# Two-layer decoder: FFN, biased self-attention, memory cross-attention, second FFN

A Trainium2 kernel in raw Bass, and a series of changes to it. Each change is traced through the code, then its result is given.

The kernel runs two layers of four normalised stages: an FFN, self-attention with caches, cross-attention to a memory, and a second FFN. SP loads weights into two ring slots; ACT cuts each into a high part `w_hi`, DVE cuts the remainder `w_lo`, and PE sums three products of the high and low parts of weights and activations in PSUM. The 544 tokens are handled as two halves of 272, each filling part of one bank, so that `update_half` can renormalise and add one half while PE still works on the other. Normalisation factors are found by PE column sums, an ACT square root and a DVE reciprocal, then spread over a bank by PE. No order is implicit between engines: counting semaphores such as `chunk_done`, `u_lo_ready`, `y_ready` and `y_spread` order every reuse of a bank or slot.

## The inputs

The reference program's inputs, by name, type and shape:

~~~text
x_prompt: float32 [1, 512, 1024]
x_sample: float32 [1, 32, 1024]
mem_prompt: float32 [1, 256, 1024]
cache_a_k: float32 [2, 1, 512, 8, 64]
cache_a_v: float32 [2, 1, 512, 8, 64]
cache_b_k: float32 [2, 1, 512, 4, 2, 64]
cache_b_v: float32 [2, 1, 512, 4, 128]
cache_mem_k: float32 [2, 1, 256, 4, 128]
cache_mem_v: float32 [2, 1, 256, 4, 128]
norm_g: float32 [2, 8, 1024]
w_ffn_gu: float32 [2, 2, 1024, 5632]
w_ffn_dn: float32 [2, 2, 2816, 1024]
w_in: float32 [2, 1024, 3072]
rel_bias: float32 [2, 8, 257]
diff_lambda: float32 [2, 4, 64]
subln_g: float32 [2, 128]
w_out: float32 [2, 1024, 1024]
mem_norm_g: float32 [2, 1024]
w_cq: float32 [2, 1024, 512]
w_ckv: float32 [2, 1024, 1024]
w_co: float32 [2, 512, 1024]
~~~

## The kernel

This version passes the check below. Parts that the changes do not touch are left out, as marked.

~~~python
import math
import numpy as np
import concourse.bass as bass
import concourse.mybir as mybir
F32 = mybir.dt.float32
F32R = mybir.dt.float32r
ACT = mybir.ActivationFunctionType
ALU = mybir.AluOpType
AX = mybir.AxisListType
DEPTH, D, DFF = 2, 1024, 2816
SEQ, SAMPLE, NMEM, PAST = 512, 32, 256, 512
T = SEQ + SAMPLE
H = T // 2
KD = D // 128
KF = DFF // 128
NT = SEQ // 128
TABW = 640
EPS = 1e-6
MASKED = -1e30
SLOPES = [2.0 ** (-8.0 * (h + 1) / 4) for h in range(4)]
LAM_INIT = [0.8 - 0.6 * math.exp(-0.3 * n) for n in range(DEPTH)]
GU, DN, IN, OUT, CKV, CQ, CO = 22, 8, 12, 4, 4, 2, 2
AT_IN = GU + DN
AT_OUT = AT_IN + IN
AT_CKV = AT_OUT + OUT
AT_CQ = AT_CKV + CKV
AT_CO = AT_CQ + CQ
AT_FFN = [0, AT_CO + CO]
PAIRS = AT_FFN[1] + GU + DN
DNB = KF // 2
GROUPS = (0, 128, 144)
R_BANK = 6
FFN_PIECES = [(m, None) for m in range(7)] + [(7, 0), (7, 1)]
OUT_PIECES = [(m, None) for m in range(8)]
CO_PIECES = [(m, None) for m in range(4)] + [(m, 0) for m in range(4, 8)] + [(m, 1) for m in range(4, 8)]
PIECES = (FFN_PIECES, OUT_PIECES, CO_PIECES, FFN_PIECES)
Y_AT = [sum(len(p) for p in PIECES[:n]) for n in range(5)]
S_AT = [sum(len(p) - 1 for p in PIECES[:n]) for n in range(5)]
def y_count(l, st, p):
    return l * Y_AT[4] + Y_AT[st] + p + 1
def s_count(l, st, p):
    return l * S_AT[4] + S_AT[st] + max(p, 1)
def piece_of(st, m, half):
    return PIECES[st].index((m, half))
def half_of(half):
    return slice(0, T) if half is None else slice(half * H, half * H + H)
def rows_of(i):
    return 128 if i < NT else SAMPLE
def keys_of(unit):
    if unit["kind"] == "C":
        return NMEM
    return 128 * (unit["i"] + 1) if unit["i"] < NT else PAST + SAMPLE
# ... lines 53 to 59 left out
    def use(kind, **more):
        it = {"use": kind, "slot": n["slot"], **more}
        n["slot"] += 1
        slot_users.append(it)
        return it
# ... lines 65 to 120 left out
OWN, CROSS, TOTAL, OWN_COUNT, SLOT_USERS, UNITS = schedule()
def build(nc, x_prompt, x_sample, mem_prompt, cache_a_k, cache_a_v, cache_b_k, cache_b_v,
# ... lines 123 to 127 left out
    def place(name, shape, dtype=F32, offset=None):
        size = int(np.prod(shape[1:])) * 4
        if offset is None:
            offset = at[0]
            at[0] += (size + 31) // 32 * 32
        return nc.alloc_sbuf_tensor_at(name, shape, dtype, offset=offset)
# ... lines 134 to 213 left out
    SQ = (sq_gu, sq_in, sq_cq, sq_gu)
# ... lines 215 to 225 left out
    psum = nc.alloc_psum_tensor("psum", [128, 8, 512], F32)
    flat = psum[:, :, :].rearrange("p b n -> p (b n)")
    rev_dram = nc.dram_tensor("bias_rev_dram", [16, 768], F32, kind="Internal").ap()
    tab_dram = nc.dram_tensor("bias_tab_dram", [16, 128, TABW], F32, kind="Internal").ap()
    def sem(name):
        return nc.alloc_semaphore(name)
# ... lines 232 to 271 left out
    def two(tile):
        return tile.rearrange("p (b n) -> p b n", b=2)
    def tile_of(tensor, k):
        if isinstance(k, int):
            return tensor[:, k, :]
        return tensor[:, bass.ds(k, 1), :].rearrange("p o n -> p (o n)")
    def banks(b, n=H):
        return psum[:, b:b + 2, 0:n]
    def slot_ap(slot, rows, n, start=0):
        return flat[0:rows, slot * 1024 + start:slot * 1024 + start + n]
# ... lines 282 to 288 left out
    def w_blocks(ring, slot, n=8):
        return ring[:, slot, 0:n * 128]
    def slot_free(index, l):
        it = SLOT_USERS[index]
        if it["use"] == "cache":
            return cache_kept, l * TOTAL["cache"] + it["cache"] + 1
        if it["use"] == "out":
            return split_lo, l * TOTAL["split"] + it["split"] + 1
        if it["of"]["kind"] == "C":
            return expd, l * TOTAL["expd"] + it["expd"] + 1
        return biased, l * TOTAL["biased"] + it["biased"] + 1
    def in_bank(g, m):
        return 6 if (g, m) == (0, 2) else 2 * (m % 2)
    CQ_BANK = (0, 2, 4, 2)
    def probs_at(it):
        return probs[:, it["place"], :] if it["place"] < 4 else square[:, it["place"] - 4, :]
    def settled(engine):
        engine.sem_inc(passed)
# ... lines 307 to 312 left out
        def load(pair, slot, src, first=False, n=8):
            if not first:
                sp.wait_ge(w_hi_ready, 2 * pair + slot - 1)
                sp.wait_ge(w_lo_ready, 2 * pair + slot - 1)
                settled(sp)
            blocks = w_blocks(w_raw, slot, n).rearrange("p (k n) -> p k n", k=src.shape[1])
            sp.dma_start(blocks, src).then_inc(w_loaded[slot], 16)
        def ffn(l, f):
            base = l * PAIRS + AT_FFN[f]
            gu, dn = w_gu_v[2 * l + f], w_dn_v[2 * l + f]
            if f:
                for s in range(2):
                    load(base, s, gu[:, :, s * DFF:s * DFF + 128])
            with sp.Fori(1, GU) as j:
                for s in range(2):
                    load(base + j, s, gu[:, :, bass.ds(j * 128 + s * DFF, 128)])
            with sp.Fori(0, DN) as m:
                for s in range(2):
                    load(base + GU + m, s, dn[:, s * DNB:(s + 1) * DNB, bass.ds(m * 128, 128)], n=DNB)
        def pair(base, w, j):
            for s in range(2):
                load(base + j, s, w[:, :, bass.ds(j * 256 + s * 128, 128)])
        def tiles(base, w, pairs, start=0):
            with sp.Fori(start, pairs) as j:
                pair(base, w, j)
        k_cache = [fl(cache_a_k), fl2(cache_b_k)]
        v_cache = [fl(cache_a_v), fl(cache_b_v)]
        def load_cache_keys(l, g, k):
            index = g * 4 + k
            if index >= 2:
                sp.wait_ge(slot_ready, l * TOTAL["slot"] + cache_slot[index - 2] + 1)
            sp.dma_start(kc_nat[:, k % 2, :], k_cache[g][l][bass.ds(k * 128, 128), :]
                           ).then_inc(kc_loaded[k % 2], 16)
        def load_table(l, h):
            if h >= 2:
                sp.wait_ge(biased, l * TOTAL["biased"] + (h - 1) * (NT + 1))
            sp.dma_start(table[:, h % 2, :], tab_dram[l * 8 + h]).then_inc(tab_loaded[h % 2], 16)
# ... lines 350 to 422 left out
        def store_keys(l, g, prompt, sample):
            pool.wait_ge(nat_kept, l * 32 + g * 16 + 8)
            settled(pool)
            pool.dma_start(prompt[l].rearrange("(i p) n -> p i n", p=128), k_nat[:, 0:NT, :]).then_inc(k_stored, 16)
            settled(pool)
            pool.dma_start(sample[l], k_nat[0:SAMPLE, NT, :]).then_inc(k_stored, 16)
        def store_values(l, g, prompt, sample):
            pool.wait_ge(nat_kept, l * 32 + g * 16 + 16)
            settled(pool)
            pool.dma_start(prompt[l].rearrange("(i p) n -> p i n", p=128),
                           v_nat[:, 0:NT, g * 512:(g + 1) * 512]).then_inc(v_stored, 16)
            settled(pool)
            pool.dma_start(sample[l], v_nat[0:SAMPLE, NT, g * 512:(g + 1) * 512]).then_inc(v_stored, 16)
        def pad_query(l, it):
            u, (side, place_) = it["of"], it["pad"]
            part = slice(64 * side, 64 * side + 64)
            tile = u["h"] // 2 if u["kind"] == "A" else 8 + u["h"]
            rows = rows_of(u["i"])
            if it["pad_free"] is not None:
                pool.wait_ge(slot_ready, l * TOTAL["slot"] + it["pad_free"] + 1)
                settled(pool)
            pool.tensor_copy(q_pad[part, side, place_, 0:rows], qk[part, tile, u["i"] * 128:u["i"] * 128 + rows]
                             ).then_inc(q_padded, 1)
# ... lines 446 to 469 left out
    def _(pe):
        def turn(out, src):
            rows = src.shape[0]
            return pe.transpose(out, src, ident[0:rows, 0:rows])
        def chunk(pair, slot, bank, inputs, blocks, first, last, count=None):
            pe.wait_ge(w_lo_ready, 2 * pair + slot + 1)
            for b, k in enumerate(blocks):
                if count:
                    count(k)
                product(slot, b, bank, inputs(k), first and b == 0, last and b == len(blocks) - 1)
            return pe_last[0]
        pe_last = [None]
        def product(slot, b, bank, xs, start, stop, half=None):
            hi, lo = xs
            wh = w_hi[:, slot, b * 128:(b + 1) * 128]
            wl = w_lo[:, slot, b * 128:(b + 1) * 128]
            n = hi.shape[-1]
            halves = [(0, H), (H, T)] if n == T else [(0, n)]
            for w, xx, s0, s1 in ((wh, hi, start, False), (wh, lo, False, False), (wl, hi, False, stop)):
                for part, (c0, c1) in enumerate(halves):
                    if half in (None, part):
                        pe_last[0] = pe.matmul(psum[:, bank + part, 0:c1 - c0], w, xx[:, c0:c1], start=s0, stop=s1)
        def half_chunk(pair, slot, bank, inputs, blocks, half, first, last, before=None):
            pe.wait_ge(w_lo_ready, 2 * pair + slot + 1)
            for b, k in enumerate(blocks):
                if before:
                    before(k)
                product(slot, b, bank, inputs(k), first and b == 0, last and b == len(blocks) - 1, half)
            return pe_last[0]
        def token_sums(sums, half, bank, col):
            for i, start in enumerate(GROUPS):
                t = half * H + start
                mm = pe.matmul(psum[:, bank, col + i:col + i + 1], sums[:, t:t + 128], ones[:, 0:1], start=True, stop=True)
            return mm
        def spread(cols, col, bank):
            for i in range(2):
                turn(psum[:, bank, i * 128:(i + 1) * 128], cols[:, col + i:col + i + 1].broadcast_to([128, 128]))
            return pe.matmul(psum[:, bank, 256:H], cols[:, col + 2:col + 3].broadcast_to([128, 128]),
                             ident[:, 112:128], start=True, stop=True)
        def norm_y(l, st, half):
            p = len(PIECES[st]) - 1 if half or st == 1 else piece_of(st, 7, 0)
            pe.wait_ge(y_summed, s_count(l, st, p))
            token_sums(sumsq, half, 4 + half, 0).then_inc(y_norm, 1)
        def spread_y(l, st, half):
            pe.wait_ge(y_inverse, 8 * l + 2 * st + half + 1)
            pe.wait_ge(y_ready, y_count(l, st, len(PIECES[st]) - 1 if half else piece_of(st, 7, None if st == 1 else 0)))
            spread(inv_y, 3 * half, R_BANK + half).then_inc(y_spread, 1)
        def norm_x(q, bank):
            pe.wait_ge(x_summed, 6 * q + 6)
            token_sums(sumx, 0, bank, 0)
            token_sums(sumx, 1, bank, 3).then_inc(x_norm, 1)
        def spread_x(q, half, bank):
            pe.wait_ge(x_inverse, q + 1)
            spread(inv_x, 3 * half, bank).then_inc(x_spread, 1)
        def first_chunks(pair, q, before=None, between=None):
            def arrived(half):
                def wait(k):
                    pe.wait_ge(u_lo_ready, 16 * q + 8 * half + k + 1)
                    if before and half == 0 and k == 4:
                        before()
                return wait
            half_chunk(pair, 0, 0, u_in, range(KD), 0, True, True, arrived(0))
            if between:
                between()
            half_chunk(pair, 1, 2, u_in, range(KD), 0, True, True)
            half_chunk(pair, 0, 0, u_in, range(KD), 1, True, True, arrived(1)).then_inc(chunk_done, 1)
            half_chunk(pair, 1, 2, u_in, range(KD), 1, True, True).then_inc(chunk_done, 1)
        def u_in(k):
            return u_hi[:, k, :], u_lo[:, k, :]
        def h_in(k):
            return h_hi[:, k, :], h_lo[:, k, :]
        def ffn(l, f):
            q = 4 * l + 3 * f
            n = 2 * l + f
            st = 3 * f
            base = l * PAIRS + AT_FFN[f]
            def tile(pair, bank, local):
                for s in range(2):
                    pe.wait_ge((gate_scaled, up_scaled)[s], n * KF + local - 1)
                    chunk(pair, s, bank + 2 * s, u_in, range(KD), True, True).then_inc(chunk_done, 1)
            late_norms(base, q)
            chunk(base + 1, 0, 4, u_in, range(KD), True, True).then_inc(chunk_done, 1)
            norm_x(q, 7)
            def early(k):
                if k == 4:
                    spread_x(q, 0, 7)
# ... lines 556 to 558 left out
            pe.wait_ge(r_pre_kept, 2 * q + 2)
            half_chunk(base + 1, 1, 6, u_in, range(KD), 1, True, True).then_inc(chunk_done, 1)
            with pe.Fori(1, GU // 2) as j:
                tile(base + 2 * j, 0, 2 * j)
                tile(base + 2 * j + 1, 4, 2 * j + 1)
            pe.wait_ge(h_lo_ready, (n + 1) * KF - 1)
            for m in range(2):
                down(l, st, n, base + GU + m, m, m)
            with pe.Fori(1, 3) as j:
                for m in range(2):
                    down(l, st, n, base + GU + 2 * j + m, m, 2 * j + m)
            down(l, st, n, base + GU + 6, 0, 6)
            pair = base + GU + 7
            pe.wait_ge(y_ready, y_count(l, st, 5))
            half_chunk(pair, 0, 2, h_in, range(DNB), 0, True, False)
            half_chunk(pair, 1, 2, h_in, range(DNB, KF), 0, False, True).then_inc(half_done, 1)
            half_chunk(pair, 0, 2, h_in, range(DNB), 1, True, False).then_inc(chunk_done, 1)
            norm_y(l, st, 0)
            def early(k):
                if k == DNB + 5:
                    spread_y(l, st, 0)
            half_chunk(pair, 1, 2, h_in, range(DNB, KF), 1, False, True, early).then_inc(chunk_done, 1)
        def late_norms(pair, q):
            l, st = divmod(q - 1, 4)
            if q:
                first_chunks(pair, q, lambda: norm_y(l, st, 1), lambda: spread_y(l, st, 1))
            else:
                first_chunks(pair, q)
        def down(l, st, n, pair, parity, m):
            if not (isinstance(m, int) and m < 2):
                pe.wait_ge(y_ready, l * Y_AT[4] + Y_AT[st] + m - 1)
            chunk(pair, 0, 2 * parity, h_in, range(DNB), True, False).then_inc(chunk_done, 1)
            pe.wait_ge(h_lo_ready, (n + 1) * KF)
            chunk(pair, 1, 2 * parity, h_in, range(DNB, KF), False, True).then_inc(chunk_done, 1)
        def attention(l, steps):
            for step in steps:
                for it in step["uses"]:
                    slot = it["slot"] % 2
                    if it["slot"] >= 2:
                        pe.wait_ge(*slot_free(it["slot"] - 2, l))
                    if it["use"] == "cache":
                        tile, width = it["tile"], 128
                        if it["of_kind"] == "C":
                            pe.wait_ge(cmk_loaded, l * 16 + 16)
                            src = cmk_nat[:, tile, :]
                        else:
                            pe.wait_ge(kc_loaded[tile % 2], l * 64 + 32 * (it["of_kind"] == "B") + 16 * (tile // 2 + 1))
                            src = kc_nat[:, tile % 2, :]
                        for m in range(4):
                            mm = turn(slot_ap(slot, 128, 128, m * 128), src[:, m * 128:(m + 1) * 128])
                    elif it["use"] == "out":
                        if it["tile"] >= 4:
                            pe.wait_ge(head_normed, l * 8 + 2 * (it["tile"] - 3))
                        elif it["slot"] < OWN_COUNT["slot"]:
                            pe.wait_ge(o_kept, l * TOTAL["unit"] + 2 * (NT + 1) * (it["tile"] + 1))
                        else:
                            pe.wait_ge(o_kept, l * TOTAL["unit"] + OWN_COUNT["unit"] + (NT + 1) * (it["tile"] + 1))
                        for i in range(NT + 1):
                            mm = turn(slot_ap(slot, 128, rows_of(i), i * 128),
                                      o_nat[0:rows_of(i), it["tile"] % 4, i, :])
                    else:
                        mm = score(l, it, slot)
                    mm.then_inc(slot_ready, 1)
                for u in step["turn"]:
# ... lines 623 to 685 left out
        for k in range(KD):
            turn(psum[:, 4, k * 18:(k + 1) * 18], gains_nat[:, k * 128:(k + 1) * 128])
        turn(psum[:, 4, KD * 18:KD * 18 + 2], sub_nat[:, :]).then_inc(setup_t, 1)
        pe.wait_ge(x_loaded, 32)
        for k in range(KD):
# ... lines 691 to 698 left out
        for l in range(DEPTH):
            base = l * PAIRS
            ffn(l, 0)
            def turn_fresh(g, m):
                index = g * 8 + m - 4
                pe.wait_ge(fresh_ready, l * 24 + g * 12 + m + 1)
                par = m % 2
                if not (isinstance(g, int) and g == 0 and m < 6):
                    pe.wait_ge(nat_kept, l * 32 + 2 * index - 2)
                for i in range(NT + 1):
                    mm = turn(flat[0:rows_of(i), 2048 + par * 1024 + i * 128:2048 + par * 1024 + i * 128 + 128],
                              fresh[:, par, i * 128:i * 128 + rows_of(i)])
                mm.then_inc(fresh_turned, 1)
            q = 4 * l + 1
            def norms(k):
                if k == 3:
                    norm_x(q, 4)
                if k == 6:
                    spread_x(q, 0, 4)
                    spread_x(q, 1, 5)
# ... lines 719 to 748 left out
            def memory_norms(k):
                pe.wait_ge(m_lo_ready, l * 8 + k + 1)
                if k == 3:
                    pe.wait_ge(m_lo_ready, l * 8 + 8)
                    norm_y(l, 1, 0)
                    norm_y(l, 1, 1)
# ... lines 755 to 786 left out
            def cross_out(m, bank, half=None):
                j, t = divmod(m, 2)
                pe.wait_ge(w_lo_ready, 2 * (base + AT_CO) + j + 1)
                for k in range(4):
                    product(j % 2, 2 * k + t, bank, u_in(k), k == 0, k == 3, half)
                if t and half != 0:
                    pe_last[0].then_inc(chunk_done, 1)
                else:
                    pe_last[0].then_inc(cross_tile, 1)
            for m in range(4):
                if m >= 2:
# ... lines 798 to 820 left out
    def _(act):
        def copy(out, src, scale=1.0):
            return act.activation(out, src, ACT.Copy, scale=scale)
        def cut_hi(pair, slot, first=False, n=8):
            act.wait_ge(w_loaded[slot], 16 * (pair + 1))
            if not first:
                act.wait_ge(chunk_done, 2 * pair + slot - 1)
            copy(w_blocks(w_hi, slot, n), w_blocks(w_raw, slot, n)).then_inc(w_hi_ready, 1)
        def keep_y(y, l, st, p, post, bank):
            m, half = PIECES[st][p]
            cols = half_of(half)
            if m >= 2:
                before = (m - 2, half) if (m - 2, half) in PIECES[st] else (m - 2, None)
                act.wait_ge(y_summed, s_count(l, st, piece_of(st, *before)))
            if half is None:
                src, sq, dst = banks(bank), two(square[:, m % 2, :]), two(y[:, m, :])
            else:
                src, sq, dst = psum[:, bank + half, 0:H], square[:, m % 2, cols], y[:, m, cols]
            act.activation(sq, src, ACT.Square).then_inc(y_squared, 1)
            act.activation(dst, src, ACT.Copy, scale=gains[:, m, post:post + 1]).then_inc(y_ready, 1)
        def root_of_y(l, st, half):
            act.wait_ge(y_norm, 8 * l + 2 * st + half + 1)
            act.activation(root_y[:, 3 * half:3 * half + 3], psum[:, 4 + half, 0:3], ACT.Sqrt, bias=eps[:, :], scale=1.0 / D
                           ).then_inc(y_root, 1)
        def root_of_x(q, bank):
            act.wait_ge(x_norm, q + 1)
            act.activation(root_x[:, :], psum[:, bank, 0:6], ACT.Sqrt, bias=eps[:, :], scale=1.0 / D).then_inc(x_root, 1)
        def keep_r(q, half, bank):
            act.wait_ge(x_spread, 2 * q + half + 1)
            copy(r_pre[:, half_of(half)], psum[:, bank, 0:H]).then_inc(r_pre_kept, 1)
        def high(q, half, k, gain):
            act.wait_ge(x_ready, 8 * q + (4 * half + k // 2 + 1 if q else k + 1))
            cols = half_of(half)
            act.activation(u_hi[:, k, cols], x[:, k, cols], ACT.Copy, scale=gains[:, k, gain:gain + 1]).then_inc(u_hi_ready, 1)
        def square_x(q, half, p):
            act.wait_ge(x_ready, 8 * q + (4 * half + p + 1 if q else 2 * p + 2))
            cols = half_of(half)
            act.activation(SQ[q % 4][:, 2 * p:2 * p + 2, cols], x[:, 2 * p:2 * p + 2, cols], ACT.Square).then_inc(x_squared, 1)
        def warm(function):
            act.activation(warmed[:, :], eps[:, :], function).then_inc(warm_done, 1)
        def early_half(q, gain, keep_late, root_late, cut_second):
            for k in range(4):
                high(q, 0, k, gain)
            keep_late()
            for k in range(4, 6):
                high(q, 0, k, gain)
            root_late()
            cut_second()
            for k in range(6, KD):
                high(q, 0, k, gain)
            for p in range(4):
                square_x(q, 0, p)
        def late_half(q, gain, pair):
            for k in range(KD):
                high(q, 1, k, gain)
            cut_hi(pair + 1, 0)
            for p in range(4):
                square_x(q, 1, p)
            cut_hi(pair + 1, 1)
        def ffn(l, f, post, gain):
            q, n = 4 * l + 3 * f, 2 * l + f
            st = 3 * f
            base = l * PAIRS + AT_FFN[f]
            def tile(pair, parity, local, n_next=8, first=False):
                if not first:
                    cut_hi(pair + 1, 0, n=n_next)
                act.wait_ge(gate_scaled, n * KF + local + 1)
                act.activation(gate[:, parity, :], gate[:, parity, :], ACT.Silu).then_inc(gate_silu, 1)
                if not first:
                    cut_hi(pair + 1, 1, n=n_next)
                act.wait_ge(hidden, n * KF + local + 1)
                copy(tile_of(h_hi, local), up[:, parity, :]).then_inc(h_hi_ready, 1)
            root_of_x(q, 7)
# ... lines 894 to 903 left out
            for m in range(DN - 1):
                cut_hi(base + GU + m + 1, 0, n=DNB)
                act.wait_ge(chunk_done, 2 * (base + GU + m) + 2)
                keep_y(y_ffn, l, st, m, post, 2 * (m % 2))
                cut_hi(base + GU + m + 1, 1, n=DNB)
# ... lines 909 to 913 left out
            def keep_late():
                act.wait_ge(chunk_done, 2 * after)
                keep_y(y_ffn, l, st, 8, post, 2)
            if more:
# ... lines 918 to 923 left out
        def attention(l, steps):
            for step in steps:
                for it in step["uses"]:
# ... lines 927 to 931 left out
                    if u["kind"] == "C":
                        act.wait_ge(negated, l * 20 + it["unit_here"] + 1)
                        if it["before"]:
                            act.wait_ge(turned, l * TOTAL["unit"] + it["before"]["unit"] + 1)
                        act.activation(p, slot_ap(it["slot"] % 2, rows, n), ACT.Exp, bias=negmax[0:rows, s % 8:s % 8 + 1],
                                       accum_out=rowsum[0:rows, s % 8:s % 8 + 1]).then_inc(expd, 1)
# ... lines 938 to 955 left out
        def scale_table(l, h):
            act.wait_ge(biased, l * TOTAL["biased"] + (7 * 5 if h == 0 else 40 + 10 * (h - 1)))
            copy(table[:, h % 2, :], dist[:, :], scale=-SLOPES[h]).then_inc(tab_scaled, 1)
# ... lines 959 to 975 left out
        for l in range(DEPTH):
# ... lines 977 to 1029 left out
            def keep_cross(p):
                m, half = CO_PIECES[p]
                if half is None or half == 1:
                    if m % 2:
                        act.wait_ge(chunk_done, 2 * crossed + m // 2 + 1)
                    else:
                        act.wait_ge(cross_tile, l * 8 + (m // 2 + 1 if half is None else 6 + (m - 4) // 2 + 1))
                else:
                    act.wait_ge(cross_tile, l * 8 + 2 + m - 4 + 1)
                keep_y(y_mix, l, 2, p, 5, 2 * (m % 2) if half is None else 2 * (m - 4))
# ... lines 1040 to 1049 left out
            def keep_late():
                keep_cross(10)
                keep_cross(11)
# ... lines 1053 to 1062 left out
    def _(dve):
        def stt(out, a, scalar, b, op0, op1):
            return dve.scalar_tensor_tensor(out=out, in0=a, scalar=scalar, in1=b, op0=op0, op1=op1)
        def cut_lo(pair, slot, n=8):
            dve.wait_ge(w_hi_ready, 2 * pair + slot + 1)
            dve.tensor_tensor(w_blocks(w_lo, slot, n), w_blocks(w_raw, slot, n),
                              w_blocks(w_hi, slot, n).bitcast(F32), ALU.subtract).then_inc(w_lo_ready, 1)
        def add_y(l, st, p):
            m, half = PIECES[st][p]
            if m == 0:
                return
            cols = half_of(half)
            dve.wait_ge(y_squared, y_count(l, st, p))
            if p > 1:
                dve.wait_ge(y_summed, s_count(l, st, p - 1))
            dve.tensor_tensor(sumsq[:, cols], square[:, 0, cols] if m == 1 else sumsq[:, cols], square[:, m % 2, cols],
                              ALU.add).then_inc(y_summed, 1)
        def recip_y(l, st, half):
            dve.wait_ge(y_root, 8 * l + 2 * st + half + 1)
            dve.reciprocal(inv_y[:, 3 * half:3 * half + 3], root_y[:, 3 * half:3 * half + 3]).then_inc(y_inverse, 1)
        def low(q, half, k, gain):
            cols = half_of(half)
            dve.wait_ge(u_hi_ready, 16 * q + 8 * half + k + 1)
            stt(u_lo[:, k, cols], x[:, k, cols], gains[:, k, gain:gain + 1], u_hi[:, k, cols].bitcast(F32),
                ALU.mult, ALU.subtract).then_inc(u_lo_ready, 1)
        def update_half(l, st, y, half, gain, between=None):
            q = 4 * l + st + 1
            cols = half_of(half)
            r = psum[:, R_BANK + half, 0:H].rearrange("p (o n) -> p o n", o=1).broadcast_to([128, 2, H])
            dve.wait_ge(y_spread, 8 * l + 2 * st + half + 1)
            for p in range(4):
                part = y[:, 2 * p:2 * p + 2, cols]
                dve.tensor_tensor(part, part, r, ALU.mult).then_inc(y_normed, 1)
                if p and gain is not None:
                    low(q, half, 2 * p - 2, gain)
                    low(q, half, 2 * p - 1, gain)
                dve.wait_ge(y_normed, 8 * (q - 1) + 4 * half + p + 1)
                into = x[:, 2 * p:2 * p + 2, cols]
                dve.tensor_tensor(into, part, into, ALU.add).then_inc(x_ready, 1)
                if between:
                    between(p)
            if gain is not None:
                dve.wait_ge(x_ready, 8 * q + 4 * half + 4)
                low(q, half, KD - 2, gain)
                low(q, half, KD - 1, gain)
        def sum_x(q, half):
            cols = half_of(half)
            s = SQ[q % 4]
            n = 6 * q + 3 * half
            dve.wait_ge(x_squared, 8 * q + 4 * half + 4)
            dve.tensor_tensor(s[:, 0:4, cols], s[:, 0:4, cols], s[:, 4:8, cols], ALU.add).then_inc(x_summed, 1)
            dve.wait_ge(x_summed, n + 1)
            dve.tensor_tensor(s[:, 0:2, cols], s[:, 0:2, cols], s[:, 2:4, cols], ALU.add).then_inc(x_summed, 1)
            dve.wait_ge(x_summed, n + 2)
            dve.tensor_tensor(sumx[:, cols], s[:, 0, cols], s[:, 1, cols], ALU.add).then_inc(x_summed, 1)
        def inverse_x(q):
            dve.wait_ge(x_root, q + 1)
            dve.reciprocal(inv_x[:, :], root_x[:, :]).then_inc(x_inverse, 1)
        def late_sums(q, pair):
            sum_x(q, 0)
            cut_lo(pair + 1, 0)
            sum_x(q, 1)
            cut_lo(pair + 1, 1)
        def ffn(l, f, gain):
            q, n = 4 * l + 3 * f, 2 * l + f
            st = 3 * f
            base = l * PAIRS + AT_FFN[f]
            def tile(pair, parity, local, n_next=8, first=False):
                dve.wait_ge(chunk_done, 2 * pair + 1)
                if not (isinstance(local, int) and local < 2):
                    dve.wait_ge(h_hi_ready, n * KF + local - 1)
                    dve.wait_ge(h_lo_ready, n * KF + local - 1)
                dve.tensor_tensor(two(gate[:, parity, :]), banks(4 * parity), two(r_pre[:, :]), ALU.mult).then_inc(gate_scaled, 1)
                if not first:
                    cut_lo(pair + 1, 0, n_next)
                dve.wait_ge(chunk_done, 2 * pair + 2)
                dve.tensor_tensor(two(up[:, parity, :]), banks(4 * parity + 2), two(r_pre[:, :]), ALU.mult).then_inc(up_scaled, 1)
                dve.wait_ge(gate_silu, n * KF + local + 1)
                dve.wait_ge(up_scaled, n * KF + local + 1)
                dve.tensor_tensor(up[:, parity, :], up[:, parity, :], gate[:, parity, :], ALU.mult).then_inc(hidden, 1)
                if not first:
                    cut_lo(pair + 1, 1, n_next)
                dve.wait_ge(h_hi_ready, n * KF + local + 1)
                dve.tensor_tensor(tile_of(h_lo, local), up[:, parity, :], tile_of(h_hi, local).bitcast(F32),
                                  ALU.subtract).then_inc(h_lo_ready, 1)
# ... lines 1148 to 1159 left out
                cut_lo(base + GU + m + 1, 1, DNB)
            after = base + GU + DN
            more = l + 1 < DEPTH or f == 0
            add_y(l, st, 7)
            recip_y(l, st, 0)
            def between(p):
                if p == 1 and more:
                    cut_lo(after, 0)
                if p == 2:
                    add_y(l, st, 8)
                if p == 3:
                    recip_y(l, st, 1)
                    if more:
                        cut_lo(after, 1)
            update_half(l, st, y_ffn, 0, gain if more else None, between)
            update_half(l, st, y_ffn, 1, gain if more else None)
            if more:
                late_sums(q + 1, after)
        def attention(l, steps):
            for t, step in enumerate(steps):
                for it in step["uses"]:
                    slot = it["slot"] % 2
                    if it["use"] == "score":
                        bias(l, it, slot)
                    elif it["use"] == "cache":
                        dve.wait_ge(slot_ready, l * TOTAL["slot"] + it["slot"] + 1)
                        into = (cmk_t if it["of_kind"] == "C" else kc_t)[:, :, it["tile"] * 128:(it["tile"] + 1) * 128]
                        dve.tensor_copy(into, slot_ap(slot, 128, 512).rearrange("p (m n) -> p m n", m=4)).then_inc(cache_kept, 1)
                    elif it["tile"] < 4:
                        out_tile(l, it, slot)
# ... lines 1190 to 1194 left out
        def out_tile(l, it, slot):
# ... lines 1196 to 1198 left out
            if tile >= 4:
                dve.tensor_scalar(u_hi[:, tile, :], src, sub_gain[:, :], None, ALU.mult).then_inc(split_hi, 1)
            else:
                dve.tensor_copy(u_hi[:, tile, :], src).then_inc(split_hi, 1)
            dve.wait_ge(split_hi, l * TOTAL["split"] + it["split"] + 1)
            high = u_hi[:, tile, :].bitcast(F32)
            if tile >= 4:
                stt(u_lo[:, tile, :], src, sub_gain[:, :], high, ALU.mult, ALU.subtract).then_inc(split_lo, 1)
            else:
                dve.tensor_tensor(u_lo[:, tile, :], src, high, ALU.subtract).then_inc(split_lo, 1)
        def bias(l, it, slot):
            u, s = it["of"], it["score"]
# ... lines 1211 to 1213 left out
            if u["kind"] == "C":
                dve.reduce_max(negmax[0:rows, col], slot_ap(slot, rows, n), AX.X).then_inc(rowmax, 1)
                dve.wait_ge(rowmax, l * 20 + it["unit_here"] + 1)
                dve.tensor_scalar(negmax[0:rows, col], negmax[0:rows, col], -1.0, None, ALU.mult).then_inc(negated, 1)
# ... lines 1218 to 1224 left out
            if it["before"]:
                dve.wait_ge(turned, l * TOTAL["unit"] + it["before"]["unit"] + 1)
            settled(dve)
            start = PAST - 128 * u["i"]
            dve.tensor_tensor_reduce(out=probs_at(it)[0:rows, 0:n], in0=slot_ap(slot, rows, n),
                                     in1=table[0:rows, head % 2, start:start + n], scale=-1.0, scalar=3e38,
                                     op0=ALU.add, op1=ALU.min, accum_out=negmax[0:rows, col]).then_inc(biased, 1)
        def combine(l, u):
            s0, s1 = (it["score"] for it in u["scores"])
# ... lines 1234 to 1243 left out
            stt(first[0:rows, 0:n], second[0:rows, 0:n], mapscale[0:rows, par:par + 1],
                first[0:rows, 0:n], ALU.mult, ALU.add).then_inc(combined, 1)
        def keep_nat(l, g, m):
            index, par = g * 8 + m - 4, m % 2
            if g == 1 and m == 4:
                dve.wait_ge(k_stored, l * 64 + 32)
            dve.wait_ge(fresh_turned, l * 16 + index + 1)
            into = k_nat[:, :, (m - 4) * 128:(m - 3) * 128] if m < 8 else \
                v_nat[:, :, g * 512 + (m - 8) * 128:g * 512 + (m - 7) * 128]
            src = flat[:, 2048 + par * 1024:2048 + par * 1024 + 640].rearrange("p (i n) -> p i n", n=128)
            dve.tensor_copy(into[:, 0:NT, :], src[:, 0:NT, :]).then_inc(nat_kept, 1)
            dve.tensor_copy(into[0:SAMPLE, NT, :], src[0:SAMPLE, NT, :]).then_inc(nat_kept, 1)
# ... lines 1256 to 1312 left out
        for l in range(DEPTH):
            base = l * PAIRS
            dve.wait_ge(u_lo_ready, 64 * l + 16)
            dve.tensor_copy(gains[:, :, 0:9], gains_all[:, :, bass.ds(l * 8, 9)]).then_inc(gains_now, 1)
            dve.tensor_copy(gains[:, :, 9:10], gains_all[:, :, bass.ds(l + 16, 1)]).then_inc(gains_now, 1)
# ... lines 1318 to 1325 left out
            for g in range(2):
                for m in range(12):
                    w = g * 12 + m
                    if w == 0:
                        inverse_x(q)
                        dve.wait_ge(r_pre_kept, 2 * q + 2)
                    dve.wait_ge(chunk_done, 2 * (base + AT_IN) + w + 1)
                    if w >= 2:
                        before = w - 2
# ... lines 1335 to 1372 left out
            def memory_tile(m):
                if m < KD:
                    dve.wait_ge(chunk_done, 2 * (base + AT_CKV) + m + 1)
                    if m >= 6:
                        dve.wait_ge(kv_turned, l * 8 + m - 1)
                    dst = mk_t[:, m, :] if m < 4 else mv_t[:, m % 2, :]
                    dve.tensor_copy(dst, psum[:, m % 2, 0:NMEM]).then_inc(kv_kept, 1)
                    cut_lo(base + AT_CKV + m // 2 + 1, m % 2)
                if m >= 1:
                    t = m - 1
                    dve.wait_ge(kv_turned, l * 8 + t + 1)
                    dst = (mk_nat if t < 4 else mv_nat)[:, :, (t % 4) * 128:(t % 4 + 1) * 128]
                    dve.tensor_copy(dst, psum[:, 2 + t % 2, 0:NMEM].rearrange("p (i n) -> p i n", i=2)).then_inc(kv_nat, 1)
            recip_y(l, 1, 0)
            recip_y(l, 1, 1)
            update_half(l, 1, y_mix, 0, 4, memory_tile)
            update_half(l, 1, y_mix, 1, 4, lambda p: memory_tile(4 + p))
            memory_tile(KD)
            q = 4 * l + 2
            sum_x(q, 0)
            sum_x(q, 1)
            cut_lo(base + AT_CQ + 1, 0)
            cut_lo(base + AT_CQ + 1, 1)
            inverse_x(q)
            dve.wait_ge(r_pre_kept, 2 * q + 2)
            for m in range(4):
                if m >= 2:
                    cut_lo(base + AT_CQ + 2, m - 2)
                dve.wait_ge(chunk_done, 2 * (base + AT_CQ) + m + 1)
                stt(two(qc[:, m, :]), banks(CQ_BANK[m]), 128 ** -0.5, two(r_pre[:, :]), ALU.mult, ALU.mult).then_inc(qc_ready, 1)
            attention(l, CROSS)
            crossed = base + AT_CO
            add_y(l, 2, 1)
# ... lines 1406 to 1411 left out
            recip_y(l, 2, 0)
            def between(p):
                if p == 0:
                    add_y(l, 2, 8)
                    add_y(l, 2, 9)
                if p == 1:
                    cut_lo(crossed + 2, 0)
                if p == 2:
                    add_y(l, 2, 10)
                    add_y(l, 2, 11)
                if p == 3:
                    recip_y(l, 2, 1)
                    cut_lo(crossed + 2, 1)
            update_half(l, 2, y_mix, 0, 6, between)
            update_half(l, 2, y_mix, 1, 6)
            dve.wait_ge(mem_stored, l * 32 + 32)
            late_sums(q + 1, crossed + 2)
            ffn(l, 1, 8)
        for i in range(NT + 1):
            dve.wait_ge(y_turned, i + 1)
            if i >= 2:
                dve.wait_ge(y_stored[i % 2], 16 * (i // 2))
            dve.tensor_copy(y_nat[0:rows_of(i), i % 2, :], slot_ap(i % 2, rows_of(i), D)).then_inc(y_kept, 1)
    block_cm.__exit__(None, None, None)
_INS = ["x_prompt", "x_sample", "mem_prompt", "cache_a_k", "cache_a_v", "cache_b_k", "cache_b_v",
        "cache_mem_k", "cache_mem_v", "norm_g", "w_ffn_gu", "w_ffn_dn", "w_in", "rel_bias",
        "diff_lambda", "subln_g", "w_out", "mem_norm_g", "w_cq", "w_ckv", "w_co"]
_OUTS = [(1, SEQ, D), (1, SAMPLE, D), (DEPTH, 1, SEQ, 8, 64), (DEPTH, 1, SEQ, 8, 64),
         (DEPTH, 1, SEQ, 4, 2, 64), (DEPTH, 1, SEQ, 4, 128), (DEPTH, 1, NMEM, 4, 128), (DEPTH, 1, NMEM, 4, 128),
         (DEPTH, 1, SAMPLE, 8, 64), (DEPTH, 1, SAMPLE, 8, 64), (DEPTH, 1, SAMPLE, 4, 2, 64), (DEPTH, 1, SAMPLE, 4, 128)]
def kernel(**inputs):
# ... lines 1443 to 1448 left out
    for name in _INS:
        a = _np.ascontiguousarray(inputs[name])
        arrays[f"in_{name}"] = a
        args.append(nc.dram_tensor(f"in_{name}", a.shape, _mybir.dt.from_np(a.dtype), kind="ExternalInput").ap())
    for i, shape in enumerate(_OUTS):
        args.append(nc.dram_tensor(f"out_{i}", shape, _mybir.dt.float32, kind="ExternalOutput").ap())
# ... lines 1455 to 1458 left out
~~~

## The check

Each version is built for the chip and then run in the instruction-level simulator with its race detector on. The run must end, and the outputs must be finite and agree with the reference within bounds. A version can fail by a data race (a PSUM bank conflict among them), a semaphore race, a deadlock, NaN or inf, wrong values, a read of memory that it has not written, or a refusal by the build. The simulator fills memory that was never written with NaN and refuses most reads of bytes that still belong to an earlier tile.

## Change 1, to the kernel above

~~~diff
--- before.py
+++ after.py
@@ -496,6 +496,9 @@
                     before(k)
                 product(slot, b, bank, inputs(k), first and b == 0, last and b == len(blocks) - 1, half)
             return pe_last[0]
+        def spin(n, out):
+            for _ in range(n):
+                pe.matmul(out, ident[:, :], ident[:, :], start=True, stop=True)
         def token_sums(sums, half, bank, col):
             for i, start in enumerate(GROUPS):
                 t = half * H + start
@@ -528,10 +531,14 @@
                     if before and half == 0 and k == 4:
                         before()
                 return wait
+            if before:
+                spin(6, psum[:, 0, 0:128])
             half_chunk(pair, 0, 0, u_in, range(KD), 0, True, True, arrived(0))
             if between:
                 between()
             half_chunk(pair, 1, 2, u_in, range(KD), 0, True, True)
+            if before:
+                spin(20, psum[:, 1, 0:128])
             half_chunk(pair, 0, 0, u_in, range(KD), 1, True, True, arrived(1)).then_inc(chunk_done, 1)
             half_chunk(pair, 1, 2, u_in, range(KD), 1, True, True).then_inc(chunk_done, 1)
         def u_in(k):
@@ -607,6 +614,8 @@
                         for m in range(4):
                             mm = turn(slot_ap(slot, 128, 128, m * 128), src[:, m * 128:(m + 1) * 128])
                     elif it["use"] == "out":
+                        if it["tile"] == 4:
+                            spin(10, slot_ap(slot, 128, 128))
                         if it["tile"] >= 4:
                             pe.wait_ge(head_normed, l * 8 + 2 * (it["tile"] - 3))
                         elif it["slot"] < OWN_COUNT["slot"]:
~~~

The change adds a `spin` helper that issues extra `ident` matmuls on the tensor engine, into banks 0 and 1 inside `first_chunks` and into the slot ahead of output tile 4 in `attention`. Two things are to be checked: whether every earlier reader of banks 0 and 1 has finished when `spin` writes them, and whether the `slot_free` wait covers the slot's last reader before `spin(10, ...)`.

`late_norms` passes `before` only for `q` above 0. `spin(6, psum[:, 0, 0:128])` has no wait of its own, but `spread_y(l, st, 0)` stands ahead of it on PE. In an FFN it sits inside the last `half_chunk`. After cross-attention, the `u_lo_ready` wait behind the spin could never pass without it, since `update_half` first waits for `y_spread`. That `spread_y` waits for `y_ready` at piece 7 and for DVE's `y_inverse`. Bank 0's last ACT reader is FFN piece 6 or `CO_PIECES[4]`, both earlier in ACT's strict FIFO; DVE's earlier reads of the bank precede its `recip_y` in DVE's. `spin(20, psum[:, 1, 0:128])` follows `between()`, whose `y_ready` wait covers the last piece, so also `CO_PIECES[8]` in bank 1. Half 1 opens its group in bank 1 only afterwards.

In `attention`, `pe.wait_ge(*slot_free(it["slot"] - 2, l))` stands above the `out` branch. It waits on `cache_kept`, `split_lo`, `expd` or `biased`, each raised by the last instruction that reads that slot. Tile 4 needs `head_normed`, hence earlier scores with lower numbers, so its slot number is at least 2. The first `turn` overwrites the spun columns.

Verdict: it passes the check.

Result: the version passed the check.

## Change 2, to the kernel above

~~~diff
--- before.py
+++ after.py
@@ -496,6 +496,9 @@
                     before(k)
                 product(slot, b, bank, inputs(k), first and b == 0, last and b == len(blocks) - 1, half)
             return pe_last[0]
+        def spin(n):
+            for _ in range(n):
+                pe.matmul(psum[:, 7, 384:512], ident[:, :], ident[:, :], start=True, stop=True)
         def token_sums(sums, half, bank, col):
             for i, start in enumerate(GROUPS):
                 t = half * H + start
@@ -528,10 +531,14 @@
                     if before and half == 0 and k == 4:
                         before()
                 return wait
+            if before:
+                spin(6)
             half_chunk(pair, 0, 0, u_in, range(KD), 0, True, True, arrived(0))
             if between:
                 between()
             half_chunk(pair, 1, 2, u_in, range(KD), 0, True, True)
+            if before:
+                spin(20)
             half_chunk(pair, 0, 0, u_in, range(KD), 1, True, True, arrived(1)).then_inc(chunk_done, 1)
             half_chunk(pair, 1, 2, u_in, range(KD), 1, True, True).then_inc(chunk_done, 1)
         def u_in(k):
@@ -607,6 +614,8 @@
                         for m in range(4):
                             mm = turn(slot_ap(slot, 128, 128, m * 128), src[:, m * 128:(m + 1) * 128])
                     elif it["use"] == "out":
+                        if it["tile"] == 4:
+                            spin(10)
                         if it["tile"] >= 4:
                             pe.wait_ge(head_normed, l * 8 + 2 * (it["tile"] - 3))
                         elif it["slot"] < OWN_COUNT["slot"]:
~~~

The change adds a `spin` helper issuing extra `ident` matmuls into `psum[:, 7, 384:512]`, called twice in `first_chunks` and once before output tile 4 in `attention`. Two things are to be checked: whether columns 384:512 of bank 7 hold no live data of another user at each call, and whether no accumulation group is open in bank 7 when `spin` issues `start=True`.

`update_half` reads `psum[:, R_BANK + half, 0:H]`, so half 1 reads bank 7, columns 0 to 271, and `spread` writes just those. `spin` writes columns 384 to 511, so no byte of that factor is lost. A bank is guarded whole, though: the Trainium skill's PSUM page makes two engines on one bank and quadrant collide whichever columns they use.

On PE, `between()` runs `spread_y(l, st, 1)` into bank 7 and raises `y_spread`. DVE's half 1 then starts four multiplies that read bank 7. PE goes on to the slot 1 `half_chunk` and `spin(20)`. Up to there it has waited for `u_lo_ready` at `16 * q + 8` and `w_lo_ready` at `2 * pair + 2`, both raised before DVE enters half 1. The first wait past those multiplies, in `arrived(1)`, comes after the spin.

No group is open in bank 7, as `spread` closes each product. A second fault is `spin(6)` after cross-attention, while ACT may still read bank 7 for `CO_PIECES[11]`. The update of `y_ffn` in the first FFN comes earlier in the layer, so its multiplies meet the PE write first.

Verdict: it fails with a data race.

Result: the version failed with a data race.

~~~text
PsumBankConflict: PSUM bank conflict (core 0): PE WRITE(psum) and the earlier DVE READ(psum) both use PSUM bank 7, partitions 0-31, and nothing orders them: the earlier instruction is DVE instruction #234 and engine PE is only synchronized with DVE instructions through #231. Two engines may not access one 2048-byte PSUM bank within the same 32-partition quadrant at the same time, reads included and whether or not their bytes overlap (here partitions 0-127 on DVE and 0-127 on PE): the bank is one single-ported RAM per partition and the hardware does not arbitrate. On trn2 the NEFF runs to completion and NRT reports TRAINIUM_NC_ERROR_TYPE_PSUM_COLLISION (NRT_EXEC_COMPLETED_WITH_ERR, code 1004), a colliding read can return corrupted data and a colliding Activation or DVE write is mostly dropped; measured for every pairing of a PE write, an Activation read or write and a DVE read or write in one block, clean across quadrants and across banks. Order the two with a semaphore wait, or put them on different banks. (neuron-cc's scheduler fences such pairs, in a pass concourse does not run; Tile serializes the accesses to each PSUM bank.)
[cut]
~~~

## Change 3, to the kernel above

~~~diff
--- before.py
+++ after.py
@@ -521,19 +521,34 @@
         def spread_x(q, half, bank):
             pe.wait_ge(x_inverse, q + 1)
             spread(inv_x, 3 * half, bank).then_inc(x_spread, 1)
-        def first_chunks(pair, q, before=None, between=None):
-            def arrived(half):
-                def wait(k):
-                    pe.wait_ge(u_lo_ready, 16 * q + 8 * half + k + 1)
-                    if before and half == 0 and k == 4:
-                        before()
-                return wait
-            half_chunk(pair, 0, 0, u_in, range(KD), 0, True, True, arrived(0))
-            if between:
-                between()
-            half_chunk(pair, 1, 2, u_in, range(KD), 0, True, True)
-            half_chunk(pair, 0, 0, u_in, range(KD), 1, True, True, arrived(1)).then_inc(chunk_done, 1)
-            half_chunk(pair, 1, 2, u_in, range(KD), 1, True, True).then_inc(chunk_done, 1)
+        def first_chunks(pair, q, norm_late=None, spread_late=None):
+            def sweep(slot, bank, half, weight, part, first=False, last=False):
+                for k in range(KD):
+                    u = (u_hi, u_lo)[part]
+                    pe.wait_ge((u_hi_ready, u_lo_ready)[part], 16 * q + 8 * half + k + 1)
+                    if first and half == 0 and slot == 0 and k == 4 and norm_late:
+                        norm_late()
+                    pe_last[0] = pe.matmul(psum[:, bank + half, 0:H], weight[:, slot, k * 128:(k + 1) * 128],
+                                           u[:, k, half * H:half * H + H], start=first and k == 0, stop=last and k == KD - 1)
+                return pe_last[0]
+            pe.wait_ge(w_hi_ready, 2 * pair + 1)
+            sweep(0, 0, 0, w_hi, 0, first=True)
+            pe.wait_ge(w_lo_ready, 2 * pair + 1)
+            sweep(0, 0, 0, w_lo, 0)
+            pe.wait_ge(w_hi_ready, 2 * pair + 2)
+            sweep(1, 2, 0, w_hi, 0, first=True)
+            if spread_late:
+                spread_late()
+            pe.wait_ge(w_lo_ready, 2 * pair + 2)
+            sweep(1, 2, 0, w_lo, 0)
+            sweep(0, 0, 0, w_hi, 1, last=True)
+            sweep(1, 2, 0, w_hi, 1, last=True)
+            sweep(0, 0, 1, w_hi, 0, first=True)
+            sweep(0, 0, 1, w_lo, 0)
+            sweep(1, 2, 1, w_hi, 0, first=True)
+            sweep(0, 0, 1, w_hi, 1, last=True).then_inc(chunk_done, 1)
+            sweep(1, 2, 1, w_lo, 0)
+            sweep(1, 2, 1, w_hi, 1, last=True).then_inc(chunk_done, 1)
         def u_in(k):
             return u_hi[:, k, :], u_lo[:, k, :]
         def h_in(k):
~~~

The change rewrites `first_chunks` as `sweep` passes, so that products with `u_hi` can start before `u_lo` and `w_lo` are ready. Two things are to be checked: whether the waits in `sweep`, `norm_late` and `spread_late` form no cycle with ACT's `early_half` and DVE's `update_half`, and whether each `chunk_done` follows the last matmul that reads its weight slot and completes its banks' sums.

Before `norm_late()` PE waits for `w_hi_ready` at `2 * pair + 1` and `u_hi_ready` up to `16 * q + 5`. The latter is `high(q, 0, 4, gain)`, which `early_half` issues before `root_late()`. `norm_y` then needs the last piece in `y_summed`, which DVE adds in `between(2)` after lows 0 to 3. Before `spread_late()` come `w_lo_ready` at `2 * pair + 1`, from `between(1)`, `u_hi_ready` at `16 * q + 8`, whose tiles need `x_ready` at `8 * q + 4`, and `w_hi_ready` at `2 * pair + 2`. `spread_y` adds `y_inverse`, from `between(3)`. None of these needs the `y_spread` raised there, so no circle closes.

Twelve sweeps give each of banks 0 to 3 its three products, with one `start` and one `stop` a bank. Slot 0's sixth is `sweep(0, 0, 1, w_hi, 1, last=True).then_inc(chunk_done, 1)`; only slot 1 follows. Matmuls complete in program order, as the Trainium skill's TensorE page states. Count `2 * pair + 1` therefore covers banks 0 and 1 and frees slot 0 for `cut_hi(pair + 1, 0)`, and the final count does so for slot 1.

Verdict: it passes the check.

Result: the version passed the check.

## Change 4, on top of change 3

~~~diff
--- before.py
+++ after.py
@@ -496,6 +496,9 @@
                     before(k)
                 product(slot, b, bank, inputs(k), first and b == 0, last and b == len(blocks) - 1, half)
             return pe_last[0]
+        def spin(n):
+            for _ in range(n):
+                pe.matmul(psum[:, 7, 384:512], ident[:, :], ident[:, :], start=True, stop=True)
         def token_sums(sums, half, bank, col):
             for i, start in enumerate(GROUPS):
                 t = half * H + start
@@ -587,12 +590,13 @@
             pe.wait_ge(y_ready, y_count(l, st, 5))
             half_chunk(pair, 0, 2, h_in, range(DNB), 0, True, False)
             half_chunk(pair, 1, 2, h_in, range(DNB, KF), 0, False, True).then_inc(half_done, 1)
-            half_chunk(pair, 0, 2, h_in, range(DNB), 1, True, False).then_inc(chunk_done, 1)
-            norm_y(l, st, 0)
             def early(k):
-                if k == DNB + 5:
+                if k == 4:
+                    norm_y(l, st, 0)
+                if k == 8:
                     spread_y(l, st, 0)
-            half_chunk(pair, 1, 2, h_in, range(DNB, KF), 1, False, True, early).then_inc(chunk_done, 1)
+            half_chunk(pair, 0, 2, h_in, range(DNB), 1, True, False, early).then_inc(chunk_done, 1)
+            half_chunk(pair, 1, 2, h_in, range(DNB, KF), 1, False, True).then_inc(chunk_done, 1)
         def late_norms(pair, q):
             l, st = divmod(q - 1, 4)
             if q:
@@ -880,9 +884,9 @@
             for k in range(4, 6):
                 high(q, 0, k, gain)
             root_late()
-            cut_second()
             for k in range(6, KD):
                 high(q, 0, k, gain)
+            cut_second()
             for p in range(4):
                 square_x(q, 0, p)
         def late_half(q, gain, pair):
@@ -1100,7 +1104,7 @@
             dve.wait_ge(u_hi_ready, 16 * q + 8 * half + k + 1)
             stt(u_lo[:, k, cols], x[:, k, cols], gains[:, k, gain:gain + 1], u_hi[:, k, cols].bitcast(F32),
                 ALU.mult, ALU.subtract).then_inc(u_lo_ready, 1)
-        def update_half(l, st, y, half, gain, between=None):
+        def update_half(l, st, y, half, gain, between=None, later=None):
             q = 4 * l + st + 1
             cols = half_of(half)
             r = psum[:, R_BANK + half, 0:H].rearrange("p (o n) -> p o n", o=1).broadcast_to([128, 2, H])
@@ -1108,9 +1112,6 @@
             for p in range(4):
                 part = y[:, 2 * p:2 * p + 2, cols]
                 dve.tensor_tensor(part, part, r, ALU.mult).then_inc(y_normed, 1)
-                if p and gain is not None:
-                    low(q, half, 2 * p - 2, gain)
-                    low(q, half, 2 * p - 1, gain)
                 dve.wait_ge(y_normed, 8 * (q - 1) + 4 * half + p + 1)
                 into = x[:, 2 * p:2 * p + 2, cols]
                 dve.tensor_tensor(into, part, into, ALU.add).then_inc(x_ready, 1)
@@ -1118,8 +1119,15 @@
                     between(p)
             if gain is not None:
                 dve.wait_ge(x_ready, 8 * q + 4 * half + 4)
-                low(q, half, KD - 2, gain)
-                low(q, half, KD - 1, gain)
+                for k in range(KD):
+                    low(q, half, k, gain)
+                    if later:
+                        later(k)
+        def fold_x(q, half):
+            cols = half_of(half)
+            s = SQ[q % 4]
+            dve.wait_ge(x_squared, 8 * q + 4 * half + 4)
+            dve.tensor_tensor(s[:, 0:4, cols], s[:, 0:4, cols], s[:, 4:8, cols], ALU.add).then_inc(x_summed, 1)
         def sum_x(q, half):
             cols = half_of(half)
             s = SQ[q % 4]
@@ -1184,9 +1192,10 @@
                     add_y(l, st, 8)
                 if p == 3:
                     recip_y(l, st, 1)
-                    if more:
-                        cut_lo(after, 1)
-            update_half(l, st, y_ffn, 0, gain if more else None, between)
+            def later(k):
+                if k == 3:
+                    cut_lo(after, 1)
+            update_half(l, st, y_ffn, 0, gain if more else None, between, later)
             update_half(l, st, y_ffn, 1, gain if more else None)
             if more:
                 late_sums(q + 1, after)
@@ -1404,7 +1413,9 @@
             update_half(l, 1, y_mix, 1, 4, lambda p: memory_tile(4 + p))
             memory_tile(KD)
             q = 4 * l + 2
+            fold_x(q, 0)
             sum_x(q, 0)
+            fold_x(q, 1)
             sum_x(q, 1)
             cut_lo(base + AT_CQ + 1, 0)
             cut_lo(base + AT_CQ + 1, 1)
@@ -1436,8 +1447,10 @@
                     add_y(l, 2, 11)
                 if p == 3:
                     recip_y(l, 2, 1)
+            def later(k):
+                if k == 3:
                     cut_lo(crossed + 2, 1)
-            update_half(l, 2, y_mix, 0, 6, between)
+            update_half(l, 2, y_mix, 0, 6, between, later)
             update_half(l, 2, y_mix, 1, 6)
             dve.wait_ge(mem_stored, l * 32 + 32)
             late_sums(q + 1, crossed + 2)
~~~

The change moves `norm_y`, `spread_y`, `cut_second`, the `low` calls and two `cut_lo` calls, defines `spin`, and adds `fold_x` calls before `sum_x`. Two things are to be checked: whether the relocated `cut_lo` and `low` waits form no cycle with ACT and PE, and whether `s[:, 4:8]` is added into `s[:, 0:4]` once per half, with `x_summed` matching its waiters' counts.

The lows now follow the `p` loop. `recip_y` in `between(3)` needs `root_late()` and so `norm_late()`, which waits on `u_hi_ready`, not on `u_lo_ready`. `cut_lo(after, 1)` in `later(3)` needs `cut_second()`, which follows `high` of tiles 6 and 7 and so `x_ready` at `8 * q + 4`, raised before any `low`. PE's `spread_late()` needs no `u_lo_ready`. These moves close no circle.

At `q = 4 * l + 2` DVE runs `fold_x(q, 0)` and then `sum_x(q, 0)`. `fold_x` adds `s[:, 4:8, cols]` into `s[:, 0:4, cols]`. `sum_x` still begins with the same add, and in front of it stands only `dve.wait_ge(x_squared, 8 * q + 4 * half + 4)`: 20 for both at `q = 2`. The second add reads `s[:, 0:4, cols]` of `sq_cq` with no wait on the first one's `x_summed`. The Trainium skill's VectorE page says that the pipeline drain does not make such a read safe.

The same lines hold a second fault. The upper tiles are added twice, and `x_summed` rises by 4 a half where `n = 6 * q + 3 * half` counts 3. The unordered read is met first, inside the repeated add itself.

Verdict: it fails with a data race.

Result: the version failed with a data race.

~~~text
RaceCondition: Single-core race (core 0)
READ(sq_cq_117) without proper synchronization with prior op WRITE(sq_cq_117) which is DVE instruction #832, but this READ is only synchronized with DVE instructions through #820.
Prior Instruction I-19331 : DVE TensorTensor wait:S[x_squared]>=20 out=[dt.float32@sq_cq_117_set:[[4352, 128], [544, 4], [1, 272]]] in=[dt.float32@sq_cq_117_set:[[4352, 128], [544, 4], [1, 272]], dt.float32@sq_cq_117_set+2176:[[4352, 128], [544, 4], [1, 272]]] op=AluOpType.add  update:S[x_summed]++1
Current Instruction I-19333 : DVE TensorTensor wait:S[x_squared]>=20 out=[dt.float32@sq_cq_117_set:[[4352, 128], [544, 4], [1, 272]]] in=[dt.float32@sq_cq_117_set:[[4352, 128], [544, 4], [1, 272]], dt.float32@sq_cq_117_set+2176:[[4352, 128], [544, 4], [1, 272]]] op=AluOpType.add  update:S[x_summed]++1
~~~
